# A change to a kernel

A Trainium2 kernel in raw Bass. Each change is traced through the code before it is run; then its result is given, and at the end why.

## The inputs

From the reference program:

~~~python
D_MODEL = 1024
BATCH = 1
SEQ = 512
DEPTH = 1
SSM_CH = 16
D_SSM = 512
SSM_GROUPS = D_SSM // SSM_CH
SSM_STATE = 64
N_HEADS = 8
HEAD_DIM = 64
D_ATTN = N_HEADS * HEAD_DIM
D_MIX = D_SSM + D_ATTN
IDX_HEADS = 8
IDX_DIM = 64
TOPK_MAX = 256
Q_BLOCK = 128
D_FF = 2816
CONV_W = 3
ROPE_THETA = 10000.0
EPS = 1e-6
D_IN_PROJ = D_SSM + 3 * D_ATTN + IDX_HEADS * IDX_DIM + IDX_DIM + IDX_HEADS
kernel_name = "hymba_s5_dsa_convffn_adaln"
~~~

The reference program's inputs, by name, type and shape:

~~~text
x: float32 [1, 512, 1024]
c: float32 [1, 1024]
positions: int32 [1, 512]
w_ada: float32 [1, 1024, 6144]
b_ada: float32 [1, 6144]
norm_mix: float32 [1, 1024]
w_in: float32 [1, 1024, 2632]
ssm_log_dt: float32 [1, 32]
ssm_a_re: float32 [1, 32, 64]
ssm_a_im: float32 [1, 32, 64]
ssm_b_re: float32 [1, 32, 64, 16]
ssm_b_im: float32 [1, 32, 64, 16]
ssm_c_re: float32 [1, 32, 16, 64]
ssm_c_im: float32 [1, 32, 16, 64]
ssm_d: float32 [1, 512]
ssm_w_glu: float32 [1, 512, 512]
ssm_b_glu: float32 [1, 512]
q_norm: float32 [1, 64]
k_norm: float32 [1, 64]
out_norm_ssm: float32 [1, 512]
out_norm_attn: float32 [1, 512]
w_out: float32 [1, 1024, 1024]
norm_ffn: float32 [1, 1024]
w_up: float32 [1, 1024, 5632]
conv_w: float32 [1, 3, 5632]
conv_b: float32 [1, 5632]
w_down: float32 [1, 2816, 1024]
~~~

## The kernel

This version passes the check below. Parts that the changes do not touch are left out, as marked.

~~~python
import math
from contextlib import ExitStack
import numpy as np
import concourse.bass as bass
from concourse import mybir
F32 = mybir.dt.float32
F32R = mybir.dt.float32r
I32 = mybir.dt.int32
ALU = mybir.AluOpType
ACT = mybir.ActivationFunctionType
AX = mybir.AxisListType.X
P = 128
SEQ, D_MODEL = 512, 1024
TT, KD = SEQ // P, D_MODEL // P
HEADS, HD = 8, 64
HALF = HD // 2
CH, GROUPS, STATE = 16, 32, 64
GP = GROUPS // 2
GH = GP // 2
NG = 2 * GH
CHUNK = 8
NCH = SEQ // CHUNK
TOPK = min(256, SEQ // 4)
D_FF, CONV_W = 2816, 3
FT = D_FF // P
UPS = FT // 2
EPS = 1e-6
ARENA = 30120
UNIT = 2048
TAIL = HD + HEADS
ATT_SCALE = 1.0 / math.sqrt(HD)
WI_SCALE = HEADS ** -0.5 * HD ** -0.5
MAGIC = 12582912.0
RSQRT_GUESS = 1597463007.0
TAKEN = -3.4028234663852886e38
FUTURE = -3.0e38
MASK = -1.0e30
def parts(x, bits, n):
    out = []
    for _ in range(n - 1):
        e = math.frexp(x)[1] - bits
        out.append(math.ldexp(float(round(math.ldexp(x, -e))), e))
        x -= out[-1]
    return out + [float(np.float32(x))]
TWO_PI = parts(2 * math.pi, 8, 4)
LN2 = parts(math.log(2.0), 12, 2)
U_QI, U_K, U_Q, U_U, U_V, U_GLU, U_OUT = 0, 2, 4, 6, 8, 10, 11
U_UP = U_OUT + 4
U_DOWN = U_UP + 2 * UPS
UNITS = U_DOWN + FT // 2
ADA_DVE = (8, 6)
X_BANKS = (6, 7, 4)
COLS = {U_U: 0, U_Q: 512, U_K: 1024, U_V: 1536, U_QI: 2048}
ATT_UNITS = TT * HEADS
S5_AT = {0: ("values", 2, 0), 1: ("values", 3, 0), 2: ("V", 0, 0), 3: ("V", 0, 1), 4: ("V", 1, 0), 5: ("V", 1, 1),
         6: ("u", 0, 0), 7: ("lags", 0, 0), 10: ("lags", 1, 0), 11: ("states", 0, 0), 12: ("u", 1, 0), 13: ("states", 1, 0),
         14: ("y", 0, 0), 15: ("y", 1, 0), 18: ("g", 0, 0), 20: ("g", 1, 0),
         21: ("glu", 0, 0), 22: ("glu", 1, 0), 23: ("glu", 2, 0), 24: ("glu", 3, 0)}
# ... lines 59 to 65 stand in the diff
ROUNDS = {**{i: 2 for i in range(8)}, **{i: 4 for i in range(8, 12)}, 16: 3, 17: 3, 18: 2, 19: 1, 20: 2, 21: 2, 22: 2, 23: 1}
def top_k_rounds(i):
    t = i // HEADS + 1
    return ((t,),) * ROUNDS.get(i, 0), ((t,) if i < 24 and i % HEADS == 7 else ())
KEEP_BUSY = (*range(8, 24, 2), 28, 30)
OUT_BANK = ((0, 1, 2, 3), (4, 5, 6, 7))
LOGITS = 3
LO_DVE = U_GLU
def layer(nc, x, c, positions, w_ada, b_ada, norm_mix, w_in, ssm_log_dt, ssm_a_re, ssm_a_im, ssm_b_re,
          ssm_b_im, ssm_c_re, ssm_c_im, ssm_d, ssm_w_glu, ssm_b_glu, q_norm, k_norm, out_norm_ssm,
          out_norm_attn, w_out, norm_ffn, w_up, conv_w, conv_b, w_down, inv_freq, out):
    u_dram = nc.dram_tensor("u_dram", (SEQ, 512), F32, kind="Internal").ap()
    y_dram = nc.dram_tensor("y_dram", (SEQ, 512), F32, kind="Internal").ap()
    lag_dram = nc.dram_tensor("lag_dram", (CH, GROUPS, 2 * CHUNK - 1, CH), F32, kind="Internal").ap()
    with ExitStack() as ctx:
        def sb(name, shape, dt=F32, stack=ctx):
            return stack.enter_context(nc.sbuf_tensor(name, shape, dt))
        def sem(name):
            return ctx.enter_context(nc.semaphore(name))
        bank = [ctx.enter_context(nc.psum_tensor(f"bank{i}", [P, 512], F32)) for i in range(8)]
        xh = sb("xh", [P, TT, D_MODEL])
        w_raw = sb("w_raw", [P, 2, UNIT])
        w_hi = sb("w_hi", [P, 2, UNIT], F32R)
        w_lo = sb("w_lo", [P, 2, UNIT], F32R)
        ident = sb("ident", [P, P])
        ones = sb("ones", [P, P])
        vec_cols = sb("vec_cols", [P, 296])
        c_col = sb("c_col", [P, 3, KD])
        mod_cols = sb("mod_cols", [P, 6, KD])
        mod_pre = sb("mod_pre", [P, 2, KD])
        silu_c = c_col[:, 1, :]
        scale1, shift1, gate1, shift2, scale2, gate2 = (mod_cols[:, i, :] for i in range(6))
        wi = sb("wi", [P, TT, HEADS])
        stat = sb("stat", [P, 640])
        up32 = sb("up32", [P, 2, 512])
        act_in = ExitStack()
        act_hi = sb("act_hi", [P, KD, SEQ], F32R, act_in)
        act_lo = sb("act_lo", [P, KD, SEQ], F32R, act_in)
        act_in.close()
        s5_mem = sb("s5_mem", [P, 8192])
        mixer = ExitStack()
        arena = sb("arena", [P, ARENA], stack=mixer)
        def cut(a, *shape):
            n = math.prod(shape)
            assert a + n <= ARENA
            v = arena[:, a:a + n]
            names = "abcd"[:len(shape)]
            if len(shape) == 1:
                return v
            return v.rearrange(f"p ({' '.join(names)}) -> p {' '.join(names)}",
                               **{k: s for k, s in zip(names, shape)})
        KEYS = [P * (t + 1) for t in range(TT)]
        KEYS_AT = [sum(KEYS[:t]) for t in range(TT)]
        q_t, k_t = cut(0, 4, SEQ), cut(2048, 4, SEQ)
        v_tok = cut(4096, TT, 512)
        y_attn, y_ssm = cut(6144, TT, 512), cut(8192, TT, 512)
        pre, rot, rot_q = cut(12800, TT, 512), cut(14848, TT, 512), cut(10240, TT, 512)
        tmp = cut(16896, 512)
        ki_rot = cut(17408, 512)
        score = [cut(19880 + KEYS_AT[t], KEYS[t]) for t in range(TT)]
        bias = [cut(21160, P)] + score[1:]
        rope = cut(22440, 6, TT, HD)
        vec_rows = cut(18432, 4, P)
        tail_t = cut(17408, 512)[0:TAIL]
        ki_w = cut(19616, TT, TAIL)
        d_eye = cut(25000, GP, CH)[0:2 * CH]
        b_glu_row = cut(25512, 512)[0:1]
        square_at = [up32[:].rearrange("p a n -> p (a n)"), cut(18944, D_MODEL)]
        ada_first = cut(0, 2, KD, 2, 512)
        ada_first_acc = cut(16384, 2, 2, 512)
        halves = [[cut(a, 2, D_MODEL) for a in (26024, 28072)],
                  [s5_mem[:, a:a + 2048].rearrange("p (k n) -> p k n", k=2) for a in (2048, 6144)],
                  [cut(a, 2, D_MODEL) for a in (0, 2048)], [cut(a, 2, D_MODEL) for a in (4096, 14336)]]
        ada_late = [halves[i] for i in (0, 1, 0, 0, 2, 3)]
        gate2_w = [cut(3072, 4, D_MODEL), cut(7168, 4, D_MODEL)]
        gate1_row, gate2_row = cut(13056, D_MODEL), cut(26024, D_MODEL)
        ada_late_acc = [cut(a, D_MODEL) for a in (12032, 21288, 22440, 25000)]
# ... lines 143 to 174 left out
        hn = cut(16384, TT, D_MODEL)
# ... lines 176 to 213 left out
        S = {n: sem(n) for n in (
            "ident_ready", "ones_ready", "rows_loaded", "dt_spread", "vec_t", "c_loaded", "pos_loaded",
            "bc_loaded", "x_loaded", "ss_x_ready", "rstd_x_ready", "xn_ready", "tanh_c", "silu_ready",
# ... lines 217 to 220 left out
            "turned_read", "u_stored", "ada_next_loaded0", "ada_next_loaded1", "ada_used", "ada_sum_ready",
# ... lines 222 to 228 left out
            "state_read", "s5_state00", "s5_state01", "s5_state10", "s5_state11", "y_mm", "y_read", "y_stored0", "y_stored1", "y_loaded0", "y_loaded1", "gelu_ready", "g_t",
# ... lines 230 to 268 left out
        def _(sp):
            def load(dst, src, s):
                sp.dma_start(dst, src).then_inc(S[s], 16)
            def unit(n, dst, src):
                if n >= 2:
                    sp.wait_ge(S["lo_ready"], n - 1)
                sp.dma_start(dst, src).then_inc(S[f"raw_loaded{slot(n)}"], 16)
# ... lines 276 to 286 left out
            def later_ada(n, parts=(0, 1)):
                a, k0 = 2048 + D_MODEL * (n // 2), 4 * (n % 2)
                for h in parts:
                    load(ada_late[n][h], wa[:, k0 + 2 * h:k0 + 2 * h + 2, a:a + D_MODEL], f"ada_next_loaded{n % 2}")
# ... lines 291 to 337 left out
            sp.wait_ge(S["y_mm"], 2)
            later_ada(0, (0,))
            y_load(0)
            sp.wait_ge(S["y_mm"], 4)
# ... lines 342 to 346 left out
            sp.wait_ge(S["ada_used"], 1)
# ... lines 348 to 350 left out
            sp.wait_ge(S["ada_used"], 3)
# ... lines 352 to 356 left out
            sp.wait_ge(S["ada_used"], 4)
# ... lines 358 to 367 left out
            sp.wait_ge(S["ada_used"], 6)
            for i in range(2):
                load(gate2_w[i], wa[:, 4 * i:4 * i + 4, 5120:6144], f"ada_next_loaded{i}")
# ... lines 371 to 398 left out
        def _(pool):
            G = nc.gpsimd
            chain = [0]
            def link(ins):
                chain[0] += 1
                ins.then_inc(S["pool_chain"], 1)
                pool.wait_ge(S["pool_chain"], chain[0])
# ... lines 406 to 492 left out
                link(G.tensor_tensor(cf_i, cf_i, den, ALU.mult))
                for n in (1, 2, 4):
                    a_r, a_i = power[:, 0, 1:n + 1, :], power[:, 1, 1:n + 1, :]
                    b_r, b_i = (power[:, i, n, :].unsqueeze(1).broadcast_to([P, n, GP]) for i in range(2))
                    o_r, o_i = (power[:, i, n + 1:2 * n + 1, :] for i in range(2))
                    t1, t2 = (bb_part[i].rearrange("p g h -> p (g h)")[:, 0:GP * n].rearrange("p (n g) -> p n g", n=n)
                              for i in range(2))
                    G.tensor_tensor(o_r, a_r, b_r, ALU.mult)
                    G.tensor_tensor(t1, a_i, b_i, ALU.mult)
                    G.tensor_tensor(o_i, a_r, b_i, ALU.mult)
                    link(G.tensor_tensor(t2, a_i, b_r, ALU.mult))
                    G.tensor_tensor(o_r, o_r, t1, ALU.subtract)
                    link(G.tensor_tensor(o_i, o_i, t2, ALU.add))
                for j in range(CHUNK):
                    G.tensor_copy(power_back[:, :, j, :], power[:, :, CHUNK - 1 - j, :])
                pool.wait_ge(S["s5_loaded"], 32)
                pool.wait_ge(S["rot_ready"], 5)
                by_channel = lambda v: v.unsqueeze(2).broadcast_to([P, GP, CH])
                G.tensor_tensor(s5_bb[:, 0], s5_b[:, 0], by_channel(cf_r), ALU.mult)
                G.tensor_tensor(bb_part[0], s5_b[:, 1], by_channel(cf_i), ALU.mult)
                G.tensor_tensor(s5_bb[:, 1], s5_b[:, 0], by_channel(cf_i), ALU.mult)
                link(G.tensor_tensor(bb_part[1], s5_b[:, 1], by_channel(cf_r), ALU.mult))
                G.tensor_tensor(s5_bb[:, 0], s5_bb[:, 0], bb_part[0], ALU.subtract)
                G.tensor_tensor(s5_bb[:, 1], s5_bb[:, 1], bb_part[1], ALU.add).then_inc(S["s5_bb_ready"], 1)
                square(ur, ui, cos_t, sin_t)
                square(w3, w4, ur, ui)
                square(ur, ui, w3, w4)
                link(G.tensor_tensor(r8, mag, mag, ALU.mult))
                link(G.tensor_tensor(r8, r8, r8, ALU.mult))
                G.tensor_tensor(power_neg, power[:, 1, 1:, :], power[:, 1, 1:, :], ALU.subtract)
                link(G.tensor_tensor(r8, r8, r8, ALU.mult))
                G.tensor_tensor(power_neg, power_neg, power[:, 1, 1:, :], ALU.subtract).then_inc(S["s5_params"], 1)
            def s5_diagonals():
                mask = s5_p[0:2 * CH, 2]
                pool.wait_ge(S["d_loaded"], 32)
                pool.wait_ge(S["s5_bb_ready"], 1)
                link(G.tensor_tensor(mask, ident[0:2 * CH, 0:CH], ident[0:2 * CH, CH:2 * CH], ALU.add))
                for q in range(2):
                    hp = slice(64 * q, 64 * q + 64)
                    link(G.tensor_copy(bb_diag[hp, :, :, CH * q:CH * q + CH], s5_bb[hp]))
                G.tensor_tensor(d_eye, d_eye, mask.unsqueeze(1).broadcast_to([2 * CH, GP, CH]), ALU.mult
                                ).then_inc(S["bb_ready"], 1)
                pool.wait_ge(S["bb_ready"], 1)
            s5_rest()
            for n in (1, 2, 4, 8):
                turn_step(n)
            s5_diagonals()
            future(1)
            turn_step(16)
            future(2)
            turn_step(32)
            future(3)
            pool.wait_ge(S["turn_ready"], 1)
            pool.wait_ge(S["vt_ready"], 1)
            for part in range(3):
                source_of_v(G, link, 1, part)
            pool.wait_ge(S["rot_ready"], 9)
            pool.wait_ge(S["turned_ready"], 13)
            pool.wait_ge(S["vt_ready"], 2)
            weigh_lags(0)
            weigh_lags(1)
            pool.wait_ge(S["scanned"], 1)
            turned_state(G, link, 0, 1, state_part)
            pool.wait_ge(S["s5_state10"], 1)
            pool.wait_ge(S["s5_state11"], 1)
            pool.wait_ge(S["lo_ready"], U_GLU)
# ... lines 559 to 564 stand in the diff
            with pool.Fori(4, 2 * UPS + 10, 2) as j:
                for i in range(2):
                    pool.wait_ge(S["hi_ready"], j + (U_UP + i + 1))
                    lo(slot(U_UP + i))
            pool.wait_ge(S["hi_ready"], UNITS)
            lo(slot(UNITS - 1))
        @block.scalar
        def _(act):
            chain = [0]
            def link(ins):
                chain[0] += 1
                ins.then_inc(S["act_chain"], 1)
                act.wait_ge(S["act_chain"], chain[0])
            def hi(n, width=UNIT):
                act.wait_ge(S[f"raw_loaded{slot(n)}"], raw_count(n))
                if n >= 2:
                    act.wait_ge(S["weights_used"], n - 1)
                nc.scalar.activation(w_hi[:, slot(n), 0:width], w_raw[:, slot(n), 0:width], ACT.Copy
                                     ).then_inc(S["hi_ready"], 1)
            def load(dst, src, s):
                act.dma_start(dst, src).then_inc(S[s], 16)
            rows = lambda v, n: v.rearrange("(a p) -> a p", a=n)
            load(vec_rows[0:GP, 3, :], ssm_a_re[0].rearrange("(g q) p -> g (q p)", q=2), "rows_loaded")
            load(vec_rows[GP:2 * GP, 3, :], ssm_a_im[0].rearrange("(g q) p -> g (q p)", q=2), "rows_loaded")
            load(dt_rows[32:32 + GP, :], ssm_log_dt[0].rearrange("(g q) -> g q", q=2), "rows_loaded")
            load(vec_rows[0:48, 0, :], rows(b_ada[0], 48), "rows_loaded")
            load(vec_rows[48:56, 0, :], rows(norm_mix[0], KD), "rows_loaded")
            load(vec_rows[56:64, 0, :], rows(norm_ffn[0], KD), "rows_loaded")
            load(vec_rows[64:68, 0, :], rows(out_norm_ssm[0], 4), "rows_loaded")
            load(vec_rows[68:72, 0, :], rows(out_norm_attn[0], 4), "rows_loaded")
            load(vec_rows[0:88, 1, :], conv_w[0, 0:2, :].rearrange("j (a p) -> (j a) p", p=P), "rows_loaded")
            load(vec_rows[0:44, 2, :], rows(conv_w[0, 2, :], 44), "rows_loaded")
            load(vec_rows[44:88, 2, :], rows(conv_b[0], 44), "rows_loaded")
            act.wait_ge(S["c_loaded"], 16)
            nc.scalar.activation(c_col[:, 2, :], c_col[:, 0, :], ACT.Tanh, scale=0.5).then_inc(S["tanh_c"], 1)
            act.wait_ge(S["x_loaded"], 16 * TT)
            for t in range(TT):
                if t >= 2:
                    act.wait_ge(S["ss_x_ready"], t - 1)
                nc.scalar.activation(square_at[t % 2], xh[:, t, :], ACT.Square,
                                     accum_out=ss_x[:, t:t + 1]).then_inc(S["ss_x_ready"], 1)
            act.wait_ge(S["vec_t"], 1)
            nc.scalar.activation(vec_cols[:], bank[4][:, 0:296], ACT.Copy).then_inc(S["vec_cols_ready"], 1)
            act.wait_ge(S["rstd_x_ready"], 1)
            for t in range(TT):
                nc.scalar.activation(xh[:, t, :], xh[:, t, :], ACT.Copy, scale=rstd_x[:, t:t + 1]
                                     ).then_inc(S["xn_ready"], 1)
            act.wait_ge(S["zero_ready"], 1)
            for i in range(2):
                act.dma_start(lag_dram[:, NG * i:NG * (i + 1), 0:CHUNK - 1, :],
                              s5_mem[0:CH, 0:NG * (CHUNK - 1) * CH].rearrange("p (g l h) -> p g l h", g=NG, l=CHUNK - 1)
                              ).then_inc(S["zeros_stored"], 16)
            hi(U_QI)
            act.wait_ge(S["zeros_stored"], 32)
            for k in range(KD):
                if k == 4:
                    hi(U_QI + 1)
                    act.dma_start(pos_i, positions[0].rearrange("(a p) -> p a", p=P), allow_slow_non_contiguous=True
                                  ).then_inc(S["pos_loaded"], 16)
                    load(inv_bc, inv_freq[0].partition_broadcast(P), "bc_loaded")
                    load(gq_bc, q_norm[0].partition_broadcast(P), "bc_loaded")
                    load(gk_bc, k_norm[0].partition_broadcast(P), "bc_loaded")
                    load(b_glu_row, ssm_b_glu, "b_rows_loaded")
                    for q in range(2):
                        load(d_eye[CH * q:CH * q + CH],
                             ssm_d[0].rearrange("(g q h) -> q g h", q=2, h=CH)[q].partition_broadcast(CH), "d_loaded")
# ... lines 631 to 747 left out
            def s5(stage, half, part):
# ... lines 749 to 765 left out
                for b in range(2):
                    i = 2 * part + b
                    src = bank[6 + b]
                    if stage == "V":
                        act.wait_ge(S["v_t"], 4 * half + i + 1)
                        nc.scalar.activation(s5_v[half][:, 2 * i:2 * i + 2],
                                             src[:].rearrange("p (g r n) -> p g r n", g=2, r=2), ACT.Copy
                                             ).then_inc(S["v_ready"], 1)
                    elif stage == "u":
# ... lines 775 to 777 left out
                        nc.scalar.activation(s5_u[half][:, 8 * i:8 * i + 8], src[:].rearrange("p (g n) -> p g n", g=8),
                                             ACT.Copy).then_inc(S["u_t_read"], 1)
                    elif stage == "lags":
                        act.wait_ge(S["lag_mm"], 2 * half + i + 1)
                        nc.scalar.activation(lags[half][:, 4 * i:4 * i + 4],
                                             src[0:2 * CH, :].rearrange("p (g l h) -> p g l h", g=4, l=CHUNK),
                                             ACT.Copy).then_inc(S["lags_ready"], 1)
                    elif stage == "y":
                        act.wait_ge(S["y_mm"], 2 * half + i + 1)
                        g = GH * half + 4 * i
                        for q in range(2):
                            ins = nc.scalar.activation(
                                chunk_in.rearrange("c i (g q h) -> c q g i h", q=2, h=CH)[:, q, g:g + 4],
                                src[NCH * q:NCH * (q + 1), :].rearrange("c (g i h) -> c g i h", g=4, i=CHUNK), ACT.Copy)
                        ins.then_inc(S["y_read"], 1)
                if stage == "y":
                    ns = slice(256 * half, 256 * half + 256)
                    act.wait_ge(S["y_read"], 2 * half + 2)
                    act.dma_start(y_dram.rearrange("(c i) n -> c i n", i=CHUNK)[:, :, ns], chunk_in[:, :, ns]
                                  ).then_inc(S[f"y_stored{half}"], 16)
            def turned_probs(i):
                t = i // HEADS
                act.wait_ge(S["prob_turned"], i + 1)
                if i >= 2:
                    act.wait_ge(S["pv_done"], i - 1)
                nc.scalar.activation(prob_t[:, i % 2, 0:KEYS[t]], bank[2 + i % 2][:, 0:KEYS[t]], ACT.Copy
                                     ).then_inc(S["prob_t_ready"], 1)
            squares_done = [0]
            def square_y(n):
                y, t = (y_ssm, n - TT) if n >= TT else (y_attn, n)
                act.wait_ge(*((S["glu_read"], t + 1) if n >= TT else (S["y_attn_ready"], t + 1)))
                nth = squares_done[0]
                if nth >= 2:
                    act.wait_ge(S["ss_y_ready"], nth - 1)
                nc.scalar.activation(square_to[nth % 2], y[:, t, :], ACT.Square,
                                     accum_out=ss_y[:, (n + TT) % KD:(n + TT) % KD + 1]).then_inc(S["ss_y_ready"], 1)
                squares_done[0] += 1
            def mix_hi(k, b):
                act.wait_ge(S["mix_t"], k + 1)
                nc.scalar.activation(act_hi[:, k, :], bank[b][:], ACT.Copy,
                                     scale=vec_cols[:, C_NSSM + k:C_NSSM + k + 1]).then_inc(S["mix_t_read"], 1)
            def probs(i):
                t = i // HEADS
                act.wait_ge(S["logit_ready"], i + 1)
                if i >= 2:
                    act.wait_ge(S["prob_turned"], i - 1)
                nc.scalar.activation(prob[:, i % 2, 0:KEYS[t]], logit[:, i % LOGITS, 0:KEYS[t]], ACT.Exp, scale=-1.0,
                                     bias=neg_max[:, i:i + 1], accum_out=psum_p[:, i:i + 1]
                                     ).then_inc(S["prob_ready"], 1)
            for i in range(ATT_UNITS):
                if i != LAST_Y + 1:
                    probs(i)
                if i >= 1:
                    turned_probs(i - 1)
                if i == LAST_Y:
                    probs(i + 1)
                if i in GELU_AT:
                    half = GELU_AT[i]
                    ns = slice(256 * half, 256 * half + 256)
                    act.wait_ge(S[f"y_loaded{half}"], 16)
                    nc.scalar.activation(y_ssm[:, :, ns], y_ssm[:, :, ns], ACT.Gelu_apprx_tanh).then_inc(S["gelu_ready"], 1)
                if i in S5_AT:
                    s5(*S5_AT[i])
                if i == 3:
                    hi(U_GLU)
                if i == 5:
                    hi(U_OUT)
                for n in SQUARE_AT.get(i, ()):
                    square_y(n)
            turned_probs(ATT_UNITS - 1)
            for k in range(2):
                mix_hi(k, 6 + k % 2)
            square_y(3)
            for k in (2, 3):
                mix_hi(k, 6 + k % 2)
            hi(U_OUT + 1)
            for k in range(4, KD):
                mix_hi(k, 6 + k % 2)
            def square_h(nb, t):
                n = 4 * nb + t
                act.wait_ge(S["h_ready"], n + 1)
                if n >= 2:
                    act.wait_ge(S["ss_h_ready"], n - 1)
                nc.scalar.activation(h_square_to[n % 2], xh[:, t, 512 * nb:512 * nb + 512], ACT.Square,
                                     accum_out=ss_h[:, n:n + 1]).then_inc(S["ss_h_ready"], 1)
            def scale_h(t):
                act.wait_ge(S["rstd_h_ready"], t // 2 + 1)
                nc.scalar.activation(hn[:, t, :], xh[:, t, :], ACT.Copy, scale=rstd_h[:, t:t + 1]).then_inc(S["hn_ready"], 1)
            def modulate(k, src, cols, nth, ready):
                if nth >= 2:
                    act.wait_ge(S["mlp_in"], nth - 1)
                for dst in (up32[:, k % 2, cols], act_hi[:, k, cols]):
                    ins = nc.scalar.activation(dst, src, ACT.Identity, scale=scale2[:, k:k + 1], bias=shift2[:, k:k + 1])
                ins.then_inc(S[ready], 1)
            hi(U_OUT + 2)
            hi(U_OUT + 3)
            for t in range(TT):
                square_h(0, t)
            for t in range(2):
                square_h(1, t)
            hi(U_UP)
            scale_h(1)
            act.wait_ge(S["mod2_ready"], 1)
            act.wait_ge(S["out_mm"], 5)
            for n in range(2 * KD):
                half, k = n // KD, n % KD
                act.wait_ge(S["hn_t"], n // 2 + 1)
                modulate(k, bank[4 + n // 2 % 4][:, 2 * P * (n % 2):2 * P * (n % 2) + 2 * P],
                         slice(2 * P * half, 2 * P * half + 2 * P), n, "hn_read")
                if n == 3:
                    act.wait_ge(S["weights_used"], U_OUT + 4)
                    hi(U_UP + 1)
                    square_h(1, 2)
                    square_h(1, 3)
                elif n == 7:
                    scale_h(3)
            def hi_ahead(j, kh):
                act.wait_ge(S[f"raw_loaded{kh}"], j * 32 + (raw_count(U_UP + kh) + 32))
                act.wait_ge(S["weights_used"], j * 2 + (U_UP + kh + 1))
                nc.scalar.activation(w_hi[:, kh, :], w_raw[:, kh, :], ACT.Copy).then_inc(S["hi_ready"], 1)
            def up_out(j):
                hi_ahead(j, 0)
                for q in range(4):
                    f = (0, 1, FT, FT + 1)[q]
                    if q < 3:
                        act.wait_ge(S["up_mm"], j * 3 + (q + 1))
                    else:
                        act.wait_ge(S["weights_used"], j * 2 + (U_UP + 2))
                    nc.scalar.activation(conv[:, q, :], bank[q][:], ACT.Identity,
                                         scale=vec_cols[:, bass.ds(j * 2 + (C_W2 + f), 1)],
                                         bias=vec_cols[:, bass.ds(j * 2 + (C_CB + f), 1)]
                                         ).then_inc(S["tap_ready"], 1)
                hi_ahead(j, 1)
                for q in range(2):
                    act.wait_ge(S["conv_ready"], j * 4 + (q + 1))
                    nc.scalar.activation(conv[:, q, :], conv[:, q, :], ACT.Gelu_apprx_tanh
                                         ).then_inc(S["gelu_up"], 1)
                for q in range(2):
                    act.wait_ge(S["ff32_ready"], j * 2 + (q + 1))
                    nc.scalar.activation(ff_hi[:, bass.ds(j * 2 + q, 1), :].rearrange("p a t -> p (a t)"),
                                         up32[:, q, :], ACT.Copy).then_inc(S["ff_hi_ready"], 1)
            up_out(0)
            with act.Fori(1, UPS) as j:
                up_out(j)
# ... lines 922 to 924 left out
        def _(dve):
            V = nc.vector
            count = {}
            def link(ins, s="dve_chain"):
                count[s] = count.get(s, 0) + 1
                ins.then_inc(S[s], 1)
                dve.wait_ge(S[s], count[s])
# ... lines 932 to 934 left out
            def signal(ins, s):
                count[s] = count.get(s, 0) + 1
# ... lines 937 to 970 left out
            link(V.scalar_tensor_tensor(silu_c, c_col[:, 2, :], 1.0, c_col[:, 0, :], ALU.add, ALU.mult))
            link(V.tensor_scalar(silu_c, silu_c, 0.5, None, ALU.mult), "silu_ready")
# ... lines 973 to 975 left out
            def ada(half, ks):
                for k in ks:
                    if k % 4 == 0:
                        dve.wait_ge(S[f"ada_first_loaded{2 * half + k // 4}"], 32)
                    dst, src = ada_first_acc[:, half], ada_first[:, half, k]
                    if k == 0:
                        ins = V.tensor_scalar(dst, src, silu_c[:, 0:1], None, ALU.mult)
                    else:
                        ins = V.scalar_tensor_tensor(dst, src, silu_c[:, k:k + 1], dst, ALU.mult, ALU.add)
                    link(ins, "ada_acc_ready" if k == ADA_DVE[half] - 1 else "dve_chain")
            dve.wait_ge(S["ss_x_ready"], TT)
            link(V.tensor_scalar(ss_x, ss_x, 1 / D_MODEL, EPS, ALU.mult, ALU.add))
# ... lines 988 to 993 left out
            def late_ada(n, steps=range(4)):
                acc = ada_late_acc[n // 2]
                for k in steps:
                    src = ada_late[n][k // 2][:, k % 2, :] if n < 6 else gate2_w[n - 6][:, k, :]
                    s = silu_c[:, 4 * (n % 2) + k:4 * (n % 2) + k + 1]
                    if k == 0:
                        dve.wait_ge(S[f"ada_next_loaded{n % 2}"], 32 * (n // 2 + 1) if n < 6 else 32 * 3 + 16)
                    if k == 0 and n % 2 == 0:
                        link(V.tensor_scalar(acc, src, s, None, ALU.mult))
                    else:
                        link(V.scalar_tensor_tensor(acc, src, s, acc, ALU.mult, ALU.add),
                             "ada_used" if k == 3 else "dve_chain")
# ... lines 1006 to 1063 left out
            def rotate(src, dst, tab, t, heads, s):
                cos, sin = rope[:, tab, t, :], rope[:, tab + 1, t, :]
                sh = src.rearrange("p (h d) -> p h d", h=heads)
# ... lines 1067 to 1166 left out
                dve.wait_ge(S["logit_mm"], i + 1)
                if i >= LOGITS:
                    dve.wait_ge(S["prob_ready"], i - LOGITS + 1)
                signal(V.tensor_tensor_reduce(out=logit[:, i % LOGITS, 0:KEYS[t]], in0=bank[i % 2][:, 0:KEYS[t]], in1=bias[t],
                                              scale=q_scale[:, i:i + 1], scalar=3.0e38, op0=ALU.add, op1=ALU.min,
                                              accum_out=neg_max[:, i:i + 1]), "logit_ready")
            def heads_out(t):
                dve.wait_ge(S["pv_done"], HEADS * (t + 1))
                w = slice(HEADS * t, HEADS * (t + 1))
                link(V.reciprocal(rinv[:, w], psum_p[:, w]))
                signal(V.tensor_tensor(y_attn[:, t, :].rearrange("p (h d) -> p h d", h=HEADS),
                                       bank[4 + t % 2][:].rearrange("p (h d) -> p h d", h=HEADS),
                                       rinv[:, w].unsqueeze(2).broadcast_to([P, HEADS, HD]), ALU.mult), "y_attn_ready")
            def add_d(half):
                for i in range(2):
                    dve.wait_ge(S["lags_ready"], 2 * half + i + 1)
                    g = 4 * i
                    signal(V.tensor_tensor(lags[half][:, g:g + 4, 0, :], lags[half][:, g:g + 4, 0, :],
                                           d_eye[:, GH * half + g:GH * half + g + 4, :], ALU.add), "lag_d_added")
            def scan(half, part):
                gs = slice(GH * half, GH * (half + 1))
                flat = lambda v: v.rearrange("p g c -> p (g c)")
                er, ei = flat(turn[:, 0, gs]), flat(turn[:, 1, gs])
                zr, zi = s5_z
                t1, t2 = s5_t[half][:, 0, :], s5_t[half][:, 1, :]
                if part == 0:
                    dve.wait_ge(S["turn_ready"], 1)
                    dve.wait_ge(S["state_mm"], half + 1)
                    if half:
                        dve.wait_ge(S["s5_state00"], 1)
                    sr, si = bank[6][:], bank[7][:]
                    V.tensor_tensor(zr, sr, er, ALU.mult)
                    V.tensor_tensor(t1, si, ei, ALU.mult)
                    V.tensor_tensor(zi, si, er, ALU.mult)
                    link(V.tensor_tensor(t2, sr, ei, ALU.mult), "state_read")
                    V.tensor_tensor(zr, zr, t1, ALU.add)
                    link(V.tensor_tensor(zi, zi, t2, ALU.subtract))
                    return
                if part == 1:
                    link(V.tensor_copy(scan_r, r8[:, gs].unsqueeze(2).broadcast_to([P, GH, NCH])))
                    link(V.memset(scan_r[:, :, 0:1], 0.0))
                    fr = flat(scan_r)
                    V.tensor_tensor_scan(t1, fr, zr, 0.0, ALU.mult, ALU.add)
                    link(V.tensor_tensor_scan(t2, fr, zi, 0.0, ALU.mult, ALU.add), "scanned")
                    return
                for r in range(1 + half):
                    turned_state(V, link, half, r, s5_z[r])
            def g_lo(k):
                dve.wait_ge(S["g_t_read"], k + 1)
                signal(V.tensor_tensor(act_lo[:, k, :], bank[6 + k % 2][:], act_hi[:, k, :].bitcast(F32), ALU.subtract),
                       "glu_in")
            def gated(t):
                dve.wait_ge(S["tanh_z"], t + 1)
                signal(V.scalar_tensor_tensor(y_ssm[:, t, :], up32[:, t % 2, :], 1.0, y_ssm[:, t, :], ALU.add, ALU.mult),
                       "glu_read")
            def mix_lo(k, b):
                dve.wait_ge(S["mix_t_read"], k + 1)
                signal(V.scalar_tensor_tensor(act_lo[:, k, :], bank[b][:], vec_cols[:, C_NSSM + k:C_NSSM + k + 1],
                                              act_hi[:, k, :].bitcast(F32), ALU.mult, ALU.subtract), "mix_in")
            def norm_y(w, y, scale):
                ws = slice(4 * w, 4 * w + 4)
                link(V.tensor_scalar(ss_y[:, ws], ss_y[:, ws], scale * scale / 512, EPS, ALU.mult, ALU.add))
                rsqrt(rstd_y[:, ws], ss_y[:, ws], work[:, 0:4])
                if scale != 1:
                    link(V.tensor_scalar(rstd_y[:, ws], rstd_y[:, ws], scale, None, ALU.mult))
# ... lines 1232 to 1238 stand in the diff
                for j in (i, i + 1):
                    if j == S5_LAST_G:
                        g_lo(2)
                        g_lo(3)
                    top_k(*top_k_rounds(j))
                    if j in (HEADS + 2, 2 * HEADS + 2, 3 * HEADS + 2):
                        heads_out(i // HEADS - 1)
                    for back in (1, 2):
                        stage, half, part = S5_AT.get(j - back, ("none", 0, 0))
                        if stage == "lags" and back == 1:
                            add_d(half)
                        elif stage == "states" and back == 1:
                            for step in range(3):
                                scan(half, step)
                        elif stage == "g" and back == 1 and half == 0:
                            g_lo(0)
# ... lines 1255 to 1263 stand in the diff
            for k in range(4):
                mix_lo(k, 6 + k % 2)
            dve.wait_ge(S["ss_y_ready"], 8)
            norm_y(1, y_attn, 1)
            dve.wait_ge(S["lo_ready"], U_OUT + 1)
            lo(U_OUT + 1)
            for k in range(4, KD):
                mix_lo(k, 6 + k % 2)
            dve.wait_ge(S["gate1_sum"], 1)
            dve.wait_ge(S["gate1_row"], 16)
# ... lines 1274 to 1279 stand in the diff
            dve.wait_ge(S["x_again"], 16 * TT)
            def residual(src, gate, t, nb, ready):
                ns = slice(512 * nb, 512 * nb + 512)
                link(V.tensor_tensor(gated_out[:, t % 2, :], src[:], gate[:, ns], ALU.mult))
                signal(V.tensor_tensor(xh[:, t, ns], gated_out[:, t % 2, :], xh[:, t, ns], ALU.add), ready)
            def mixed(nb, t):
                dve.wait_ge(*((S["out_mm"], 3 * nb + t + 1) if t < TT - 1 else (S["weights_used"], U_OUT + 2 * nb + 2)))
                if t >= 2:
                    dve.wait_ge(S["h_ready"], 4 * nb + t - 1)
                residual(bank[OUT_BANK[nb][t]], gate1_row, t, nb, "h_ready")
            def rstd_of_h(tiles):
                n = len(tiles)
                ts = slice(tiles[0], tiles[-1] + 1)
                dve.wait_ge(S["ss_h_ready"], 4 + tiles[-1] + 1)
                link(V.tensor_tensor(ss_h[:, ts], ss_h[:, ts], ss_h[:, 4 + tiles[0]:4 + tiles[-1] + 1], ALU.add))
                link(V.tensor_scalar(ss_h[:, ts], ss_h[:, ts], 1 / D_MODEL, EPS, ALU.mult, ALU.add))
                rsqrt(rstd_h[:, ts], ss_h[:, ts], work[:, 64:64 + n], "rstd_h_ready")
            for t in range(TT):
                mixed(0, t)
                if t == 1:
                    lo(U_OUT + 3)
            late_ada(4)
            for t in range(2):
                mixed(1, t)
            late_ada(5)
            rstd_of_h((0, 1))
            signal(V.tensor_scalar(hn[:, 0, :], xh[:, 0, :], rstd_h[:, 0:1], None, ALU.mult), "hn_even")
            dve.wait_ge(S["ada_sum_ready"], 1)
            sums = bank[0][:, 0:2 * KD].rearrange("p (v k) -> p v k", v=2)
            b = vec_cols[:, C_BADA + 3 * KD:C_BADA + 5 * KD].rearrange("p (v k) -> p v k", v=2)
            link(V.tensor_tensor(mod_cols[:, 3:5, :], sums, b, ALU.add))
            link(V.scalar_tensor_tensor(scale2, scale2, 1.0, vec_cols[:, C_NFFN:C_NFFN + KD], ALU.add, ALU.mult),
                 "mod2_ready")
            def hn_lo(half, k):
                cols = slice(2 * P * half, 2 * P * half + 2 * P)
                dve.wait_ge(S["hn_read"], KD * half + k + 1)
                signal(V.tensor_tensor(act_lo[:, k, cols], up32[:, k % 2, cols], act_hi[:, k, cols].bitcast(F32),
                                       ALU.subtract), "mlp_in")
            lo(U_UP)
            mixed(1, 2)
            for k in range(2):
                hn_lo(0, k)
            mixed(1, 3)
            for k in range(2, 6):
                hn_lo(0, k)
                if k == 3:
                    lo(U_UP + 1)
            rstd_of_h((2, 3))
            for k in (6, 7):
                hn_lo(0, k)
            signal(V.tensor_scalar(hn[:, 2, :], xh[:, 2, :], rstd_h[:, 2:3], None, ALU.mult), "hn_even")
            for k in range(KD):
                hn_lo(1, k)
            lo(U_UP + 2)
            gate2_at = [0]
            def convolved(j, steps):
                for q in range(4):
                    f = (0, 1, FT, FT + 1)[q]
                    dve.wait_ge(S["tap_ready"], j * 4 + (q + 1))
                    V.scalar_tensor_tensor(conv[:, q, 1:], bank[q][:, 0:SEQ - 1],
                                           vec_cols[:, bass.ds(j * 2 + (C_W1 + f), 1)], conv[:, q, 1:],
                                           ALU.mult, ALU.add).then_inc(S["conv_read"], 1)
                    dve.wait_ge(S["conv_read"], j * 4 + (q + 1))
                    V.scalar_tensor_tensor(conv[:, q, 2:], bank[q][:, 0:SEQ - 2],
                                           vec_cols[:, bass.ds(j * 2 + (C_W0 + f), 1)], conv[:, q, 2:],
                                           ALU.mult, ALU.add).then_inc(S["conv_ready"], 1)
                    if q in steps:
                        late_ada(6 + gate2_at[0] // 4, (gate2_at[0] % 4,))
# ... lines 1348 to 1358 left out
            for j in range(GATE2_SUM):
                convolved(j, GATE2_AT.get(j, ()))
# ... lines 1361 to 1377 left out
        def _(pe):
# ... lines 1379 to 1383 left out
            def flip(dst, src, n=P, at=0):
                return T.matmul(dst, src, ident[at:at + n, at:at + n], is_transpose=True, start=True, stop=True)
            def over_partitions(dst, acc):
                for i in range(4):
                    ins = T.matmul(dst[:, i:i + 1], acc[:, i * P:(i + 1) * P], ones[:, 0:1], start=True, stop=True)
# ... lines 1389 to 1397 left out
            pe.wait_ge(S["silu_ready"], 1)
            def ada_direct(v):
                pe.wait_ge(S["ada_first_loaded3"], 32)
                for nb in range(4):
                    at = 2 * KD + 4 * v + nb
                    for k in range(ADA_DVE[1], KD):
                        T.matmul(bank[5][:, at:at + 1], ada_first[:, 1, k, v, nb * P:(nb + 1) * P], silu_c[:, k:k + 1],
# ... lines 1405 to 1482 left out
            def turn_head(t, ready, count, src=rot):
# ... lines 1484 to 1486 left out
                for g in range(4):
                    ins = flip(bank[4 + turned[0] % 2][:, g * P:(g + 1) * P], src[:, t, g * P:(g + 1) * P])
# ... lines 1489 to 1580 left out
            def s5(stage, half, part):
# ... lines 1582 to 1665 left out
                else:
# ... lines 1667 to 1674 left out
                    for g in range(GH):
# ... lines 1676 to 1685 left out
                        if g % 4 == 3:
                            ins.then_inc(S["y_mm"], 1)
# ... lines 1688 to 1738 left out
            pe.wait_ge(S["ada_used"], 2)
            for nb in range(2):
                ins = T.matmul(bank[4 + nb][:], ones[:], ada_late_acc[0][:, 512 * nb:512 * nb + 512], start=True, stop=True)
# ... lines 1742 to 1749 left out
            def late_sum(v):
                pe.wait_ge(S["ada_used"], 2 * v + 2)
                for i in range(2):
                    ins = over_partitions(bank[0][:, 4 * (2 * v - 2 + i):4 * (2 * v - 2 + i) + 4],
                                          ada_late_acc[v][:, 512 * i:512 * i + 512])
# ... lines 1755 to 1833 left out
            pe.wait_ge(S["ada_used"], 8)
            for i in range(2):
                ins = T.matmul(bank[6 + i][:], ones[:], ada_late_acc[3][:, 512 * i:512 * i + 512], start=True, stop=True)
# ... lines 1837 to 1876 left out
def kernel(**inputs):
# ... lines 1878 to 1887 left out
    out = nc.dram_tensor("out", (1, SEQ, D_MODEL), F32, kind="ExternalOutput").ap()
# ... lines 1889 to 1891 left out
~~~

## The check

Each version is built for the chip and then run in the instruction-level simulator with its race detector on. The run must end, and the outputs must be finite and agree with the reference within bounds. A version can fail by a data race, a semaphore race, a deadlock, NaN or inf, wrong values, a read of memory that it has not written, or a refusal by the build. The simulator fills memory that was never written with NaN and refuses most reads of bytes that still belong to an earlier tile.

## Change 1, to the kernel above

~~~diff
--- before.py
+++ after.py
@@ -59,7 +59,6 @@
 LAST_Y = 15
 S5_LAST_G = 21
 GELU_AT = {17: 0, 20: 1}
-ADA_STEPS = {21: 1, 22: 1, 23: 1, 24: 3, 25: 2, 26: 2, 27: 2}
 GATE2_AT = {1: (0, 1, 2), 2: (0,), 3: (0, 1, 2), 4: (0,)}
 GATE2_SUM = 8
 SQUARE_AT = {20: (0,), 22: (1,), 24: (4,), 25: (5,), 26: (6,), 27: (7,), 28: (2,)}
@@ -559,6 +558,23 @@
             for n in (U_GLU, U_OUT):
                 pool.wait_ge(S["hi_ready"], n + 1)
                 lo(slot(n))
+            pool.wait_ge(S["silu_ready"], 1)
+            pool.wait_ge(S["y_mm"], 4)
+            ada_part = cut(16384, D_MODEL)
+            for n in range(3):
+                acc = ada_late_acc[n // 2]
+                pool.wait_ge(S[f"ada_next_loaded{n % 2}"], 32 * (n // 2 + 1))
+                for k in range(4):
+                    src, by = ada_late[n][k // 2][:, k % 2, :], silu_c[:, 4 * (n % 2) + k:4 * (n % 2) + k + 1]
+                    if k == 0 and n % 2 == 0:
+                        ins = G.tensor_scalar(acc, src, by, None, ALU.mult)
+                    else:
+                        link(G.tensor_scalar(ada_part, src, by, None, ALU.mult))
+                        ins = G.tensor_tensor(acc, acc, ada_part, ALU.add)
+                    if k < 3:
+                        link(ins)
+                ins.then_inc(S["ada_used"], 1)
+                pool.wait_ge(S["ada_used"], n + 1)
             pool.wait_ge(S["lo_ready"], U_UP + 3)
             pool.wait_ge(S["hi_ready"], U_UP + 4)
             lo(slot(U_UP + 3))
@@ -1232,7 +1248,6 @@
                 for t in range(TT):
                     signal(V.tensor_scalar(y[:, t, :], y[:, t, :], rstd_y[:, 4 * w + t:4 * w + t + 1], None, ALU.mult),
                            "yn_ready")
-            ada_at = [0]
             for i in range(0, ATT_UNITS, 2):
                 logits(i)
                 logits(i + 1)
@@ -1255,9 +1270,6 @@
                             g_lo(1)
                         elif stage == "glu" and back == 2:
                             gated(half)
-                    for _ in range(ADA_STEPS.get(j, 0)):
-                        late_ada(ada_at[0] // 4, (ada_at[0] % 4,))
-                        ada_at[0] += 1
             dve.wait_ge(S["ss_y_ready"], 7)
             norm_y(0, y_ssm, 0.5)
             heads_out(TT - 1)
@@ -1274,6 +1286,7 @@
             for nb in range(2):
                 ns = slice(512 * nb, 512 * nb + 512)
                 link(V.tensor_tensor(gate1_row[:, ns], bank[4 + nb][:], gate1_row[:, ns], ALU.add), "gate1_read")
+            dve.wait_ge(S["ada_used"], 3)
             late_ada(3, (0, 1))
             lo(U_OUT + 2)
             late_ada(3, (2, 3))
~~~

### Trace

1. The hunks in order.
 - `ADA_STEPS` is deleted. Its sum is 1+1+1+3+2+2+2 = 12, which is three calls of four steps, n = 0, 1, 2.
 - Pool gains waits on `silu_ready` and `y_mm`, a buffer `ada_part = cut(16384, D_MODEL)`, and the three accumulations. They read `ada_late[0..2]` and `silu_c`, write `ada_late_acc[0]` and `[1]`, and raise `ada_used` three times.
 - DVE loses `ada_at` and the 12 steps in the attention loop.
 - DVE gains `dve.wait_ge(S["ada_used"], 3)` before `late_ada(3, (0, 1))`.

2. The arithmetic. For n = 0, k = 0 Pool writes `acc` = src times `by`. For k = 1..3 it writes `ada_part`, links, and adds into `acc`. For n = 1, `n % 2` is 1, so k = 0 takes the add branch into the same `acc[0]`, with silu columns 4..7. For n = 2, k = 0 starts `acc[1]` afresh with columns 0..3. The terms and columns match `late_ada`.

3. Legality. `src` is `[P, 1024]` from `cut(a, 2, D_MODEL)` or from `s5_mem`, `by` is `[P, 1]` fp32, and `acc` and `ada_part` are `[P, 1024]` fp32. All lie in SBUF, so the Trainium skill's ban on GpSimd in PSUM is not touched. `ada_part` ends at 16384 + 1024 = 17408, under `ARENA`. Every name is defined in `layer`, and `G` is Pool's own.

4. Can one Pool instruction overtake the one before it? The multiply is linked. The add for k < 3 is linked. The add for k = 3 raises `ada_used` and is followed by `pool.wait_ge(S["ada_used"], n + 1)`: 1, 2, 3. Only Pool raises it up to 3, because DVE first waits for 3. The rewrite of `ada_part` at n = 1, k = 0 therefore follows its read at n = 0, k = 3. Closed.

5. Load counts. Each `later_ada(n)` gives 2 × 16 = 32. n = 0 waits for `ada_next_loaded0` at 32, n = 1 for `ada_next_loaded1` at 32, n = 2 for `ada_next_loaded0` at 64. The formula equals `32 * (n // 2 + 1)` in `late_ada`. `ada_late[2]` reuses `halves[0]`, and SP has `wait_ge(S["ada_used"], 1)` and then `wait_ge(S["ada_used"], 3)` at the places where reuse must wait. The load lines themselves are left out, but the waited values mean the same completed n as before.

6. DVE's private count. `link` does `count[s] = count.get(s, 0) + 1` and waits for that count. With n = 0..2 gone from DVE, n = 3 increments the semaphore to 4 but waits only for 1. n = 4 waits for 2 at value 5, n = 5 for 3 at 6, n = 6 for 4 at 7, n = 7 for 5 at 8. These waits no longer hold back DVE. Is a dependent read left open?

7. After n = 3, k = 3 writes `acc[1]`, no DVE step reads `acc[1]` again. PE reads it after `ada_used` reaches 2·1+2 = 4. After n = 4, k = 3 writes `acc[2]`, `late_ada(5)` reads it. Between them `mixed(1, 0)` and `mixed(1, 1)` each issue a later DVE instruction with `link` on `dve_chain`. DVE is strict FIFO per the Trainium skill's PSUM page, and one link on the last of several independent operations is how `scan` covers all of them. So that write is covered. After n = 5, k = 3, `rstd_of_h` links further work, and `acc[2]` is read by PE at count 6.

8. The gate2 steps. n = 6, k = 3 falls at j = 2, q = 0. n = 7, k = 0 falls at j = 3, q = 0. Between them `convolved` waits on `conv_read` of later DVE operations, for q = 1, 2, 3. Closed likewise. PE waits for 8 in total: 3 from Pool and 5 from DVE.

9. Is the weak wait a semaphore race? DVE has already waited for 3, so a wait for 1, 2 or 3 is met by increments known to have happened. The waits for 4 and 5 come at n = 6 and n = 7. DVE's own increments 4 and 5 came from n = 3 and n = 4 on its own queue and were followed by linked work. The only two incrementing engines are ordered by the added wait. Closed.

10. `acc[1]` changes hands from Pool to DVE. `late_ada(3, (0, 1))` at n = 3, k = 0 reads `acc`. Pool's last write of it carries the third increment, and the added wait for 3 stands just before. PE's gate1 sum reads `acc[0]` after `ada_used` 2, whose increment follows n = 1, k = 3. Closed.

11. Deadlock. Pool needs `hi_ready` for U_OUT (ACT at i = 5), then `y_mm` 4 (stage `("y", 1, 0)` at i = 15), then SP's loads. The printed `y` stage on ACT needs no Pool output from the new block. Pool's following `lo(slot(U_UP + 3))` needs `lo_ready` at U_UP + 3, which DVE reaches after its wait for `ada_used` 3, and Pool gives that earlier. SP's waits for 1 and 3 are met sooner than before. No cycle.

12. Memory met earlier than before. DVE started at j = 21; Pool may start when y half 1 is multiplied, near i = 15. `acc[1]` is 21288..22312, above `score[3]` (20648..21160) and `bias[0]` (to 21288), below `rope` at 22440. `ada_part` 16384..17408 covers the end of `rot` (14848..16896), `tmp` and `ada_first_acc`. These belong to the projection and first-ada phases, and Pool itself waits for `rot_ready` 9 and `turned_ready` 13 before the lag work. `hn` at 16384 is written later: DVE's write of `hn[:, 0, :]` follows its `ada_used` 3 wait, and ACT's `scale_h` follows `rstd_h_ready` from DVE. That closes.

13. `acc[0]` is 12032..13056, over the tail of `rot_q` and the head of `pre`, likewise past. Where `chunk_in`, `prob`, `logit` and `square_to` lie is left out. ACT fills `chunk_in` after `y_mm` 3 and 4, and a DMA reads it until `y_stored1`; `y_mm` 4 alone does not order Pool behind that. Whether those bytes meet 12032..13056 or 16384..17408 cannot be read here, nor whether SP's left-out lines place `y_load(1)` before the second half of `later_ada(0)`. This remains the one open risk.

14. Forecast. The counts, chains, handover and lowered DVE waits all hold in the printed lines. The riskiest new access is Pool's early write of `acc[0]` and `ada_part`; the lines that order it are `pool.wait_ge(S["y_mm"], 4)` and the load wait of 32. If it fails, a data race with an unseen attention or S5 buffer comes first. A pass is the likelier result.

Verdict before the run: it passes the check (chance of passing: 62 in 100).

### Result

The version failed with a data race.

~~~text
RaceCondition: Single-core race (core 0)
WRITE(act_hi) without proper synchronization with prior op READ(s5_mem) which is Pool instruction #190, but this WRITE is only synchronized with Pool instructions through #182.
Prior Instruction I-555 :  PL TensorScalarPtr wait:S[ada_next_loaded1]>=32 out=[dt.float32@arena_set+16384:[[30120, 128], [1, 1024]]] in=[dt.float32@s5_mem_set+2048:[[8192, 128], [1, 1024]], dt.float32@c_col_set+12:[[24, 128], [1, 1]]] op0=AluOpType.mult reverse0=False op1=AluOpType.bypass reverse1=False apply_transpose=False is_tensor_scalar_addr=False is_scalar_tensor_tensor=False is_tensor_tensor_scan=False negate_second_output=False  update:S[pool_chain]++1
Current Instruction I-1199 : ACT Activation wait:S[mix_t]>=5 out=[dt.float32r@act_hi_set+2048:[[4096, 128], [1, 512]]] in=[dt.float32@bank6_set:[[512, 128], [1, 512]], 0, dt.float32@vec_cols_set+68:[[296, 128], [1, 1]], 0] func=ActivationFunctionType.Copy  update:S[mix_t_read]++1
~~~

## Trying a fix

Pool's #190 is the multiply of n = 1, k = 0: it waits for `ada_next_loaded1` at 32 and reads `halves[1]`, `s5_mem` from 2048. `act_in.close()` lets `s5_mem` reuse the bytes of `act_hi` and `act_lo`, so ACT's I-1199, `mix_hi(4)` writing `act_hi` at 4 × 512 = 2048, overwrites that source. ACT is ordered only through Pool #182. Formerly DVE read it inside the attention loop, before `norm_y` raised `yn_ready`, likely the origin of `mix_t`; moving the steps to Pool lost that order. The repair must put n = 1 before `mix_hi(4)`: `ada_used` at 2. The half at 6144 meets `mix_lo(4)` to `mix_lo(7)`, which follow `mix_t_read`, so one wait on ACT covers both. A DVE wait at `mix_lo(4)` would come too late.

~~~diff
--- before.py
+++ after.py
@@ -868,4 +868,5 @@
                 mix_hi(k, 6 + k % 2)
             hi(U_OUT + 1)
+            act.wait_ge(S["ada_used"], 2)
             for k in range(4, KD):
                 mix_hi(k, 6 + k % 2)
~~~

Pool's second `ada_used` increment follows the linked reads of both parts of `halves[1]`, so ACT's writes, and DVE's through `mix_t_read`, come after them. The third increment is ordered after the two counted, so the wait itself does not race. Pool needs `hi_ready` from i = 5, `y_mm` 4 and SP's loads, none of which should wait for `mix_hi(4)`. The remaining risk is a later collision in an unprinted buffer, or DVE's lowered private counts. Chance of passing: 84 in 100.

The patched version passed the check.

The pass confirms that ACT's wait for `ada_used` 2 closes the race; the patched version was not run on a chip. It cures the fault: `mix_hi(4)` and all that stands behind it in ACT's queue now come after Pool's n = 1, whose reads must come before those writes in any case. That `yn_ready` leads to `mix_t`, and that SP's loads do not wait for `mix_hi(4)`, rested on left-out lines.

## Why change 1 failed

The Trainium skill's overview states the rule: engines run in parallel, and only a semaphore orders their access to the same memory. Before the change DVE finished these reads by j = 25, ahead of `norm_y` on its own queue, so its later signals could carry the order. Pool raises `ada_used` after its reads, but nothing on the way to `mix_hi(4)` waited for it: the message has ACT ordered only through Pool #182, before the read. A chip could overwrite weights still being read; whether timing would hide that is not run.

The trace in hindsight. Step 12, "Memory met earlier than before", and step 13 tested only what Pool writes: `acc[1]` and `ada_part` in step 12, `acc[0]` and `ada_part` in step 13. The sources moved from DVE to Pool were not checked against their next writer. Step 3 noted that they lie in SBUF and stopped there, and step 5 followed only their reuse by SP's loads. The assumption was that a read moved to another queue needs no new guard.

The line `act_in.close()` before `s5_mem = sb("s5_mem", [P, 8192])` pointed to the shared bytes. ACT's printed waits before `mix_hi(4)` name no semaphore that Pool raises after its new reads.

Step 13 was therefore false in calling its question "the one open risk", and step 14 named the wrong riskiest access. Its fallback guess, a race with an unseen buffer, is not this fault, since both tensors are printed. The patched version adds no wait for the question in step 13; its pass shows no such race in the simulator. The count arithmetic in steps 6 to 9 stands.

To carry over. When reads move to another engine, list each source's bytes, including tensors allocated over a closed stack, and check that the next writer of those bytes is ordered after the new reader, by its own wait or through a chain of other engines' signals. The old engine's later signals may have given that order without naming it.
